# A change to a kernel

A Trainium2 kernel in raw Bass. Each change is traced through the code before it is run; then its result is given, and at the end why.

## The inputs

From the reference program:

~~~python
D_MODEL = 1024
BATCH = 1
SEQ = 256
DEPTH = 1
HEAD_DIM = 64
ATTN_HEADS = 8
ATTN_WIDTH = ATTN_HEADS * HEAD_DIM
ROPE_DIM = HEAD_DIM // 4
ROPE_THETA = 500000.0
DILATED_PATTERNS = ((128, 1), (512, 4), (2048, 16))
HG_HEADS = 4
HG_EXPAND = 128
HG_VDIM = 128
HG_KDIM = HG_HEADS * HG_EXPAND
HG_WIDTH = HG_HEADS * HG_VDIM
HG_CHUNK = 64
MIX_WIDTH = ATTN_WIDTH + HG_WIDTH
IN_SIZES = (ATTN_WIDTH, ATTN_WIDTH, ATTN_WIDTH, HG_KDIM, HG_KDIM, HG_WIDTH, HG_WIDTH)
IN_COLS = sum(IN_SIZES)
D_FF = 2816
EPS = 1e-6
NEG_INF = -1e30
DEPTH_2 = 2
CHUNK = 64
D_A = D_MODEL // 2
S5_H = 16
S5_G = D_A // S5_H
S5_P = 64
DT_MIN = 1e-3
DT_MAX = 1e-1
D_B = D_MODEL - D_A
POOL_WINDOWS = (2, 4, 8, 16)
POOL_GROUPS = len(POOL_WINDOWS)
POOL_C = D_B // POOL_GROUPS
SB_HEADS = 16
SB_HEAD_DIM = D_MODEL // SB_HEADS
SB_BLOCK = 128
N_EXPERTS = 16
N_EXPERT_GROUPS = 4
EXPERTS_PER_GROUP = N_EXPERTS // N_EXPERT_GROUPS
TOP_K = 2
D_EXPERT = 512
PLE_DIM = 256
LN_EPS = 1e-5
F32 = jnp.float32
def setup_inputs(seed=0):
    out = dict(first_inputs(seed))
    for name, value in second_inputs(seed + 1).items():
        if name != "x":
            out[name + "_2"] = value
    return out
def setup_inputs(seed=0):
    import zlib
    import numpy as np
    out = dict(_drawn_inputs(seed))
    spreads = {}
    factors = {'q_norm': 3.985,
     'k_norm': 4.227,
     's5_lambda_re_2': 64.0,
     's5_b_re_2': 3.438,
     'ffn2_norm': 3.438,
     's5_b_im_2': 6.584,
     's5_c_re_2': 2.778,
     's5_c_im_2': 3.234,
     'ln_ffn_g_2': 2.814,
     'ln_ffn_b_2': 2.954}
    for name, (base, spread) in spreads.items():
        noise = np.random.default_rng([zlib.crc32(name.encode()), seed]).standard_normal(out[name].shape)
        drawn = base * np.exp(spread * noise) if base else spread * noise
        out[name] = jnp.asarray(drawn.astype(out[name].dtype))
    for name, factor in factors.items():
        out[name] = (out[name] * factor).astype(out[name].dtype)
    return out
~~~

## The kernel

This version passes the check below. Parts that the changes do not touch are left out, as marked.

~~~python
from contextlib import ExitStack
import math
import numpy as np
import concourse.bass as bass
from concourse import mybir
from concourse.alu_op_type import AluOpType as ALU
F32 = mybir.dt.float32
I32 = mybir.dt.int32
F32R = mybir.dt.float32r
ACT = mybir.ActivationFunctionType
AX = mybir.AxisListType.X
T = 256
D = 1024
ALPHA = 4 ** 0.25
CAP = 64
# ... lines 16 to 21 stand in the diff
PARAMS = [("n1", 8), ("nm", 8), ("n2", 8), ("lb", 8), ("hgn", 1), ("qn", 64), ("kn", 64), ("lre", 16),
          ("lim", 16), ("ldt", 16), ("sd", 4), ("ps", 4), ("rb", 16), ("rw", 128), ("bre", 512), ("bim", 512)]
CONSTS = [("ident", 128), ("ones", 128), ("tri", 128), ("strict", 128), ("neg", 128), ("abias", 384),
          ("hgm", 128), ("seg", 256), ("cos", 16), ("sin", 16), ("invc", 64), ("lower", 16), ("iota", 64)]
def offsets(table):
    at, out = 0, {}
    for name, n in table:
        out[name] = (at, n)
        at += n
    return out, at
class Op:
    def __init__(self, eng, fn, after):
        self.eng, self.fn, self.after = eng, fn, after
# ... lines 35 to 38 left out
        self.flag, self.limit, self.ready = flag, limit, ready
# ... lines 40 to 42 left out
class Queues:
# ... lines 44 to 47 left out
    def put(self, eng, fn, *after):
        flat = []
        def add(x):
            if isinstance(x, (list, tuple)):
                for y in x:
                    add(y)
            elif x is not None:
                x.wanted = True
                flat.append(x)
        add(after)
        op = Op(eng, fn, flat)
        (self.main if eng == "sp" else self.q)[eng].append(op)
# ... lines 60 to 63 left out
    def split(self, flag, limit, ready):
        r = Arms(flag, limit, ready)
        ready.wanted = True
# ... lines 67 to 82 left out
    def number(self, sems):
        for eng, ops in self.main.items():
            n = 0
            def count(ops, n):
                for op in ops:
                    if op.sem is None and op.wanted:
                        n += 1
                        op.sem, op.value = sems[eng], n
                return n
            for op in ops:
                if isinstance(op, Arms):
                    each = [count(arm[eng], n) for arm in op.arms]
                    n = max(each)
                    op.pads[eng] = [(sems[eng], m, n - m) for m in each]
                    op.ends[eng].sem, op.ends[eng].value = sems[eng], n
                else:
                    n = count([op], n)
    def emit(self, eng, handle):
# ... lines 101 to 109 left out
        def run(ops, seen):
            for op in ops:
                if isinstance(op, Arms):
                    wait([op.ready], seen)
                    v = handle.value_load(op.flag, min_val=0, max_val=T)
                    with handle.If(v < op.limit):
                        arm(op, 0, dict(seen))
                    with handle.Else():
                        arm(op, 1, dict(seen))
# ... lines 119 to 123 left out
        def arm(op, which, seen):
            run(op.arms[which][eng], seen)
            sem, at, pad = op.pads[eng][which]
            if pad:
                handle.wait_ge(sem, at)
                handle.sem_inc(sem, pad)
        run(self.main[eng], {})
def build(nc, a):
    Q = Queues()
    ctx = ExitStack()
    with ctx:
        base = -(-nc.sbuf_base // 64) * 64
        mem = [0]
        def place(name, at, cols, dt=F32):
            return nc.alloc_sbuf_tensor_at(name, [128, cols], dt, offset=base + 4 * at)[:, :]
        def sb(name, cols, dt=F32):
            at = mem[0]
            mem[0] += -(-cols // 16) * 16
            return place(name, at, cols, dt)
# ... lines 143 to 145 left out
        whi, wlo = sb("whi", SPLIT * SCOLS, F32R), sb("wlo", SPLIT * SCOLS, F32R)
# ... lines 147 to 160 left out
        FB = 9728
        CS, CM = place("CS", rest, 8192), place("CM", rest + 8192, 1536)
        HS, HF = place("HS", rest + FB, 1024), place("HF", rest + FB + 1024, 1024)
        HTh, HTl = place("HTh", rest + FB + 2048, 1024, F32R), place("HTl", rest + FB + 3072, 1024, F32R)
        TMP = place("TMP", rest + FB + 4096, 2048)
        n_phase = [0]
        def phase(start=0):
            n_phase[0] += 1
            at, tag = [start], f"p{n_phase[0]}_"
            def carve(cols, dt=F32):
                at[0] += cols
                assert at[0] <= rest_cols, (at, rest_cols)
                return place(f"{tag}{at[0]}", rest + at[0] - cols, cols, dt)
            carve.at = at
            return carve
        banks = [ctx.enter_context(nc.psum_tensor(f"pb{i}", [128, 512], F32)) for i in range(8)]
        sems = {e: sem("e_" + e) for e in Q.ENGINES}
        raw_sem = [sem(f"raw{i}") for i in range(RAW)]
        hi_sem = [sem(f"hi{i}") for i in range(SPLIT)]
        lo_sem = [sem(f"lo{i}") for i in range(SPLIT)]
        used_sem = [sem(f"used{i}") for i in range(SPLIT)]
# ... lines 182 to 192 left out
        def small(n):
            at = small_at[0]
            small_at[0] += n
            assert small_at[0] <= 768
            return SM[:, at:at + n]
        def pe(fn, *after):
            return Q.put("pe", fn, *after)
        def act(fn, *after):
            return Q.put("act", fn, *after)
        def dve(fn, *after):
            return Q.put("dve", fn, *after)
        def pool(fn, *after):
            return Q.put("pool", fn, *after)
        n_misc = [0]
        def load(dst, src, *after, eng="act"):
            n_misc[0] += 1
            return Q.fixed(Q.put(eng, lambda e: e.dma_start(dst, src), *after), sem(f"d_m{n_misc[0]}"), 16, 16)
# ... lines 210 to 222 stand in the diff
        def queue_loads():
            for n, src in enumerate(plan):
                dst = raw[:, n % RAW * SCOLS:n % RAW * SCOLS + src.shape[-1]]
                free = Op("dve", None, [])
                if n >= RAW:
                    m = n - RAW
                    Q.fixed(free, lo_sem[m % SPLIT], m // SPLIT + 1)
                op = Q.put("sp", lambda e, dst=dst, src=src: e.dma_start(dst, src), free if n >= RAW else None)
                Q.fixed(op, raw_sem[n % RAW], 16 * (n // RAW + 1), 16)
                loaded.append(op)
        loaded = []
        def split_block():
            n = state["split"]
            state["split"] += 1
            cols, s, r = plan[n].shape[-1], n % SPLIT * SCOLS, n % RAW * SCOLS
# ... lines 238 to 249 stand in the diff
            def __init__(self, src):
                self.n = state["use"]
                state["use"] += 1
                assert plan[self.n].tensor.name == src.tensor.name and plan[self.n].offset == src.offset
                pump()
                assert self.n < state["split"]
                s, cols = self.n % SPLIT * SCOLS, src.shape[-1]
                self.ap = whi[:, s:s + cols], wlo[:, s:s + cols]
                self.here = split_done[self.n]
            def done(self, op):
                used[self.n] = Q.fixed(op, used_sem[self.n % SPLIT], self.n // SPLIT + 1)
# ... lines 261 to 263 left out
        bank_read = [[] for _ in range(8)]
        turn = [0]
        def bank(first=0):
            turn[0] += 1
            b = first + turn[0] % (8 - first)
            w = bank_read[b]
            bank_read[b] = []
            return b, w
# ... lines 272 to 277 left out
        def both(x, f):
            return [f(y) for y in x]
        def split2(dst, src, ready, free=None, scale=None):
            h, l = dst
            if scale is None:
                c = act(lambda e: e.copy(h, src), ready, free)
                return dve(lambda e: e.tensor_tensor(l, src, h.bitcast(F32), ALU.subtract), c)
            c = act(lambda e: e.activation(h, src, ACT.Copy, scale=scale), ready, free)
            return dve(lambda e: e.scalar_tensor_tensor(l, src, scale, h.bitcast(F32), ALU.mult, ALU.subtract), c)
# ... lines 287 to 289 left out
        rw_ready = split2((rwh, rwl), par("rw"), l_par)
        ident_split = act(lambda e: e.copy(identr, ident), l_con)
# ... lines 292 to 294 left out
        def transposes(src3, src_ready, weight, xt_read):
            out = []
            for kp in range(4):
                b, w = bank()
# ... lines 299 to 306 left out
                if weight is None:
                    r = split2([x[:, kp * 512:kp * 512 + 512] for x in (XTh, XTl)], P[:, :], t, xt_read)
                else:
                    for k in range(2):
                        i = 2 * kp + k
                        r = split2(both(XT3, lambda x: x[:, i, :]), P[:, k * 256:k * 256 + 256], [t, r] if k else t,
# ... lines 313 to 315 left out
                pump()
            return out
        def rms_transpose(x_ready, weight, xn_free, xt_read):
# ... lines 319 to 321 left out
                                                               ALU.mult, ALU.add, ss[:, t:t + 1]), x_ready, xn_free)
            s2 = dve(lambda e: e.tensor_scalar(rs, ss, 1.0 / D, 1e-6, ALU.mult, ALU.add), s1)
            s3 = act(lambda e: e.activation(rs, rs, ACT.Sqrt), s2)
            s4 = dve(lambda e: e.reciprocal(rs, rs), s3)
            for t in range(2):
# ... lines 327 to 337 stand in the diff
                W = blk.view(c=2)
                def go(e):
                    for c in range(2):
                        n = 2 * g + c
# ... lines 342 to 353 stand in the diff
                    n = 2 * g + c
                    blk = Block(w13[n])
                    b, w = bank(4)
                    P = banks[b]
                    def up(e, W=both(blk.ap, lambda x: x.rearrange("p (k c f) -> p k c f", k=8, c=2)), P=P):
                        for half in range(2):
                            for k in range(8):
                                i = mm3(e, P[:, half * 256:half * 256 + 256], both(W, lambda x: x[:, k, half, :]),
                                        both(XT3, lambda x: x[:, k, :]), k == 0, k == 7)
                        return i
                    u = pe(up, w, blk.here, xt_ready)
                    blk.done(u)
                    s = n % 4
                    hs, hf = HS[:, s * 256:s * 256 + 256], HF[:, s * 256:s * 256 + 256]
                    sl = act(lambda e, hs=hs, P=P: e.activation(hs, P[:, 0:256], ACT.Silu), u, hs_read[s])
                    if gates is not None:
                        gate, g_ready = gates(g // 2)
                        sl = pool(lambda e, hs=hs, gate=gate: e.tensor_tensor(hs, hs, gate, ALU.mult), sl, g_ready)
                    m = dve(lambda e, hs=hs, hf=hf, P=P: e.tensor_tensor(hf, hs, P[:, 256:512], ALU.mult),
# ... lines 373 to 384 stand in the diff
                x = X3[:, b // 2, (b % 2) * 512:(b % 2) * 512 + 512]
                if scale_x is None:
                    o = dve(lambda e, x=x, b=b: e.scalar_tensor_tensor(x, banks[b][:, :], scale_acc, x, ALU.mult,
                                                                       ALU.add), ready, x_ready)
                else:
# ... lines 390 to 394 left out
        def down_proj(src, lhs3, ready, first=0, kcount=8):
            free = [x for b in range(first, first + 4) for x in bank_read[b]]
            for g in range(kcount // 2):
                blk = Block(src[g])
                def go(e, g=g, W=blk.view(c=2)):
                    for c in range(2):
                        k = 2 * g + c
                        for t in range(2):
                            for h in range(2):
                                i = mm3(e, banks[first + 2 * t + h][:, :],
                                        both(lhs3, lambda x: x[:, k, t * 128:t * 128 + 128]),
                                        both(W, lambda x: x[:, c, h * 512:h * 512 + 512]), k == 0, k == kcount - 1)
# ... lines 407 to 409 left out
                pump()
            return d
        def proj_T(src, rhs3, ready, evac, kcount=8):
            for g in range(src.shape[0]):
                blk = Block(src[g])
                b, w = bank()
                P = banks[b]
                def go(e, W=blk.view(k=kcount), P=P):
                    for c in range(2):
                        for k in range(kcount):
                            i = mm3(e, P[:, c * 256:c * 256 + 256], both(W, lambda x: x[:, k, c * 128:c * 128 + 128]),
                                    both(rhs3, lambda x: x[:, k, :]), k == 0, k == kcount - 1)
# ... lines 422 to 425 left out
                pump()
            return d
        def proj_tok(src, ready, evac):
            b0, w0 = bank()
            b1, w1 = bank()
            ds = [None, None]
            for half in range(2):
                blk = Block(src[half])
                W = blk.view(k=4)
                for t, b in ((0, b0), (1, b1)):
                    def go(e, half=half, t=t, b=b, W=W):
                        for k in range(4):
                            i = mm3(e, banks[b][:, :], both(XT3, lambda x: x[:, 4 * half + k, t * 128:t * 128 + 128]),
                                    both(W, lambda x: x[:, k, :]), half == 0 and k == 0, half == 1 and k == 3)
                        return i
                    ds[t] = pe(go, blk.here, (w0, w1)[t] if half == 0 else None, ready)
                blk.done(ds[1])
                pump()
# ... lines 444 to 449 left out
        def tables(free):
# ... lines 451 to 498 left out
            while n < T:
# ... lines 500 to 534 left out
        plan_ffn(a["ffn1_w13"], a["ffn1_w2"], 11)
        plan_all(a["w_hf"], a["w_hq"], *(a["w_tok"][i] for i in range(5)), a["w_out"])
        plan_ffn(a["ffn2_w13"], a["ffn2_w2"], 11)
        plan_all(a["ab_in"])
        plan.append(a["pool_w"])
        plan.append(a["w_glu"])
        plan_all(a["ab_out"])
        for i in range(2):
            if i:
                plan_all(a["sb_q"], a["sb_k"], a["sb_v"][0], a["sb_v"][1], a["sb_out"])
# ... lines 545 to 551 stand in the diff
        d = ffn(a["ffn1_w13"], a["ffn1_w2"], 11, xt)
        x_ready = add_acc(None, 0.5, d)
        xt = rms_transpose(x_ready, par("nm"), xt, None)
        carve = phase()
        F, Gt, G, E1, E2 = (carve(1024) for _ in range(5))
        qk = [carve(1024), carve(1024)]
        V, HI, SHG = carve(1024), carve(1024), carve(1024)
        qkT = [carve(1024), carve(1024)]
        attS, ksT = G, F
        prev = carve(1536)
        NP = 3
        PB = [carve(384) for _ in range(NP)]
        PT = [carve(384) for _ in range(NP)]
# ... lines 565 to 570 left out
        proj_T(a["w_hf"], XT3, xt, evac_f)
# ... lines 572 to 657 left out
        for h in range(4):
            b, w = bank()
# ... lines 660 to 673 left out
            k = act(lambda e, h=h, P=P: e.copy(ksT[:, h * 256:h * 256 + 256], P[:, 256:512]), rd[-1])
# ... lines 675 to 677 left out
        for c in range(3):
            b, w = bank()
# ... lines 680 to 687 left out
            if c == 0:
                s = act(lambda e, P=P: e.copy(prev[:, 0:512], P[:, :]), t)
# ... lines 690 to 699 left out
        for tt in range(2):
            b, w = bank()
# ... lines 702 to 731 left out
        def rec_transposes():
            for hp in range(2):
                b, w = bank()
# ... lines 735 to 743 left out
                r = split2([x[:, (4 + 2 * hp) * 256:(6 + 2 * hp) * 256] for x in (XTh, XTl)], P[:, :], t, p_last,
# ... lines 745 to 749 left out
        for i in range(2):
            q3 = qk[i].rearrange("p (t d) -> p t d", t=2)
            for gp in range(2):
                b, w = bank()
# ... lines 754 to 762 left out
                r = act(lambda e, i=i, gp=gp, P=P: e.copy(qkT[i][:, gp * 512:gp * 512 + 512], P[:, :]), t)
# ... lines 764 to 770 left out
        def scores(h):
            r = slice((h % 2) * 64, (h % 2) * 64 + 64)
            hp = h // 2
            b, w = bank()
# ... lines 775 to 795 left out
        def turn_p(h, ready):
            p = PB[h % NP]
            b, w = bank()
# ... lines 799 to 805 left out
            r = act(lambda e: e.copy(PT[h % NP], P[:, 0:384]), t, pt_free[h % NP])
# ... lines 807 to 809 left out
        def pv(h, ready):
            if h % 2 == 0:
                pv_bank[0] = bank()
# ... lines 813 to 823 left out
            if h % 2:
                r = split2(both(XT3, lambda x: x[:, h // 2, :]), P[:, 0:256], t, p_last)
# ... lines 826 to 840 left out
        xt = rms_transpose(x_ready, par("n2"), None, None)
        d = ffn(a["ffn2_w13"], a["ffn2_w2"], 11, xt)
# ... lines 843 to 869 left out
        def state_space(xt):
            carve = phase(FB)
            uT, vT = XN[:, 0:1024], XN[:, 1024:2048]
            yh, yl = carve(1024, F32R), carve(1024, F32R)
            ygs = [x.rearrange("p (k t) -> p k t", k=4) for x in (yh, yl)]
            NB = 2
            at0 = carve.at[0]
            BU, PA, PBB, WW = ([carve(512) for _ in range(NB)] for _ in range(4))
# ... lines 878 to 884 left out
            def evac(g, P, d):
                dst = (uT, vT)[g // 2][:, (g % 2) * 512:(g % 2) * 512 + 512]
                got[g] = act(lambda e: e.copy(dst, P[:, :]), d)
                return [got[g]]
            p_last = proj_T(a["ab_in"], XT3, xt, evac)
# ... lines 890 to 905 left out
            lv = split2((yh, yl), vT, level)
# ... lines 907 to 909 left out
            for gp in range(2):
                b, w = bank()
                P = banks[b]
                def go(e, gp=gp, P=P):
                    for k in range(2):
                        g = 2 * gp + k
                        i = mm3(e, P[:, k * 256:k * 256 + 256], both(pw, lambda x: x[:, g, :]),
                                both(ygs, lambda x: x[:, g, :]), True, True)
                    return i
                t = pe(go, w, blk.here, lv)
                for k in range(2):
                    g = 2 * gp + k
                    r = split2(both(XT3, lambda x: x[:, 4 + g, :]), P[:, k * 256:k * 256 + 256], [t, r] if k else t,
# ... lines 923 to 926 left out
            pump()
# ... lines 928 to 930 left out
            free = [dict() for _ in range(NB)]
# ... lines 932 to 934 left out
            def first(j):
                q, r = j // 4, slice(32 * (j % 4), 32 * (j % 4) + 32)
                f = free[j % NB]
                b, w = bank()
# ... lines 939 to 946 left out
                cp = act(lambda e: e.copy(bu, P[:, :]), t, f.get("pe", bufs_free))
# ... lines 948 to 951 left out
                w1 = dve(lambda e: e.tensor_tensor(ww[:, 0:256], pA[:, 0:256], pA[:, 256:512], ALU.add), m1,
                         f.get("ww"))
                w2 = pool(lambda e: e.tensor_tensor(ww[:, 256:512], pB[:, 0:256], pB[:, 256:512], ALU.subtract),
# ... lines 955 to 957 left out
                z2 = dve(lambda e: e.tensor_tensor_scan(zz[:, 256:512], rj, ww[:, 256:512], 0.0, ALU.mult, ALU.add),
                         w2)
                f["ww"] = z2
                a1 = dve(lambda e: e.tensor_tensor(p1, zz, csj, ALU.mult), z2, w2)
# ... lines 962 to 965 left out
            def second(j, ready):
                q = j // 4
                if j % 4 == 0:
                    y_bank[0] = bank()
# ... lines 970 to 980 left out
                if j % 4 == 3:
# ... lines 982 to 985 left out
                    yg_done.append(split2(both(ygs, lambda x: x[:, q, :]), yg3[:, q, :], s))
            for j in range(17):
                if j < 16:
                    if y_bank[0] is not None and (turn[0] + 1) % 8 == y_bank[0][0]:
                        turn[0] += 1
# ... lines 991 to 998 left out
            cat_done = list(pool_done)
            for mp in range(2):
                b, w = bank()
                P = banks[b]
                def go(e, mp=mp, P=P):
                    for c in range(2):
                        m = 2 * mp + c
                        for k in range(4):
                            i = mm3(e, P[:, c * 256:c * 256 + 256], both(wg, lambda x: x[:, k, m * 128:m * 128 + 128]),
                                    both(ygs, lambda x: x[:, k, :]), k == 0, k == 3)
# ... lines 1009 to 1015 left out
                cat_done.append(split2([x[:, mp * 512:mp * 512 + 512] for x in (XTh, XTl)], dst, s))
            blk.done(t)
            pump()
            return down_proj(a["ab_out"], XT3, cat_done), cat_done
        def stick_breaking(xt):
            carve = phase()
            qT, kT, V = carve(2048), carve(2048), carve(2048)
            NB = 3
            ZS = [carve(384) for _ in range(NB)]
            EE = [carve(384) for _ in range(NB)]
            LL = [carve(384) for _ in range(NB)]
            WW = [carve(384) for _ in range(NB)]
# ... lines 1028 to 1039 left out
            proj_T(a["sb_q"], XT3, xt, evac_q)
            proj_T(a["sb_k"], XT3, xt, evac_k)
            for h in range(2):
                def evac_v(t, P, d, h=h):
                    r = act(lambda e: e.copy(V3[:, t, h * 512:h * 512 + 512], P[:, :]), d)
                    got["v"].append(r)
                    return [r]
                p_last = proj_tok(a["sb_v"][h], xt, evac_v)
# ... lines 1048 to 1053 left out
            def head_a(h):
                r, hp, i = slice((h % 2) * 64, (h % 2) * 64 + 64), h // 2, h % NB
                b, w = bank()
# ... lines 1057 to 1070 left out
            def head_b(h, ready):
                i = h % NB
                b, w = bank()
# ... lines 1074 to 1088 left out
            def head_c(h, ready):
                i, hv = h % NB, slice(h * 64, h * 64 + 64)
                if h % 2 == 0:
                    pvb[0] = bank()
# ... lines 1093 to 1101 left out
                if h % 2:
                    r = split2(both(XT3, lambda x: x[:, h // 2, :]), P[:, 0:256], t, p_last)
# ... lines 1104 to 1117 left out
        low = con("lower").rearrange("p (i j) -> p i j", i=4)
        def router(xt):
            carve = phase(2048)
            cmp1, cmp2 = carve(128), carve(128)
            b, w = bank()
            P = banks[b]
            rw2 = both((rwh, rwl), lambda x: x.rearrange("p (k e) -> p k e", k=8))
            def go(e):
                for t in range(2):
                    for k in range(8):
                        i = mm3(e, P[:, t * 16:t * 16 + 16], both(XT3, lambda x: x[:, k, t * 128:t * 128 + 128]),
                                both(rw2, lambda x: x[:, k, :]), k == 0, k == 7)
                return i
            t = pe(go, w, xt, rw_ready)
# ... lines 1132 to 1140 left out
            def ranks(v, groups, out, s):
                vj = v.unsqueeze(2).to_broadcast([128, groups, 4, 4])
                vi = v.unsqueeze(3).to_broadcast([128, groups, 4, 4])
                lw = low.unsqueeze(1).to_broadcast([128, groups, 4, 4])
                x, y = c1[:, 0:groups, :, :], c2[:, 0:groups, :, :]
# ... lines 1146 to 1163 left out
            b, w = bank()
# ... lines 1165 to 1167 left out
                    i = mm(e, P[:, 0:16], con("ones"), mask.rearrange("p (t e) -> p t e", t=2)[:, t, :], t == 0, t == 1)
                return i
            t = pe(go, w, gates_ready, l_con)
            s = dve(lambda e: e.tensor_reduce(wsum[:, 0:1], P[:, 0:16], AX, ALU.max), t, gates_ready)
            bank_read[b] = [s]
            return gates_ready, dve(lambda e: e.tensor_copy(flag, wsum[:, 0:1]), s)
# ... lines 1174 to 1179 stand in the diff
            def go(e):
                for t in range(2):
                    i = e.transpose(P[0:16, t * 128:t * 128 + 128], g3[:, t, :], ident)
                return i
            t = pe(go, w, gates_ready)
            gt_done = dve(lambda e: e.tensor_copy(gT[0:16, :], P[0:16, 0:256]), t, x_split[1], ple_done)
            bank_read[b] = [gt_done]
            ready = []
            for ep in range(8):
                b, w = bank(4)
# ... lines 1190 to 1192 left out
                        x = 2 * ep + k
                        i = mm(e, P[:, k * 256:k * 256 + 256], ident[0:16, x:x + 1].to_broadcast([16, 128]),
                               gT[0:16, :], True, True)
                    return i
                t = pe(go, w, gt_done)
                r = act(lambda e, ep=ep, P=P: e.copy(GG[:, 512 * ep:512 * ep + 512], P[:, :]), t, x_split[1],
# ... lines 1199 to 1205 stand in the diff
            carve(2048)
            Pm = carve(2048, F32R)
            SG = carve(4096, F32R)
            XG = [carve(2048, F32R) for _ in range(2)]
            PD = place(f"pairs{i}", rest + carve.at[0] - 2048, 4096, F32R)
            Y = carve(1024, F32R), carve(1024, F32R)
            S = [carve(512) for _ in range(2)]
            hs = [carve(128) for _ in range(2)]
            HP = [carve(256, F32R) for _ in range(2)]
            slot_gate = carve(16)
            mask2 = mask.rearrange("p (t e) -> p t e", t=2)
            b, w = bank(4)
# ... lines 1218 to 1228 left out
            oh = []
            for t in range(2):
                at = rank[:, 16 * t:16 * t + 16].unsqueeze(2).to_broadcast([128, 16, 64])
                oh.append(dve(lambda e, t=t, at=at: e.tensor_tensor(P4[:, t, :, :], iota, at, ALU.is_equal), s, ple_done))
            Pm3 = Pm.rearrange("p (t n) -> p t n", t=2)
            SG3 = SG.rearrange("p (x t) -> p x t", x=16)
            X2 = both(x_split[0], lambda x: x.rearrange("p (t d) -> p t d", t=2))
            XG5 = [x.rearrange("p (r k h n) -> p k r h n", r=2, k=8, h=2) for x in XG]
            xg_ready = {}
            PD3 = PD.rearrange("p (t x n) -> p t x n", t=2, x=16)
            PD5 = PD.rearrange("p (t x h n) -> p t x h n", t=2, x=16, h=2)
            pd = [eng(lambda e, t=t, copy=copy: copy(e)(PD5[:, t, :, :, :], P4[:, t, :, :].bitcast(F32).unsqueeze(2)
                                                        .to_broadcast([128, 16, 2, 64])), oh[t], ple_done)
                  for t, eng, copy in ((0, act, lambda e: e.copy), (1, dve, lambda e: e.tensor_copy))]
            def gather(e, P, p, ks):
                for n, k in enumerate(ks):
                    for t in range(2):
                        for x in range(2):
                            j = mm(e, P[:, n * 128:n * 128 + 128], X2[x][:, t, k * 128:k * 128 + 128],
                                   Pm3[:, t, p * 128:p * 128 + 128], t == 0 and x == 0, t == 1 and x == 1)
                return j
            def gathered(p, ks, P, ready):
                src = P.rearrange("p (k r n) -> p k r n", r=2, n=64)
                dst = [XG5[p % 2][:, ks[0]:ks[-1] + 1, :, x, :] for x in range(2)]
# ... lines 1253 to 1264 stand in the diff
                def go(e, q=q, P=banks[b]):
                    for k in range(2):
                        for t in range(2):
                            j = mm(e, P[:, k * 256 + t * 128:k * 256 + t * 128 + 128], PD3[:, t, 2 * q + k, :], identr,
                                   True, True)
                    return j
                t = pe(go, w, pd, ident_split)
                dst = SG[:, q * 512:q * 512 + 512]
                if q % 2:
                    c = act(lambda e, dst=dst, P=banks[b]: e.copy(dst, P[:, :]), t, ple_done)
                else:
                    c = dve(lambda e, dst=dst, P=banks[b]: e.tensor_copy(dst, P[:, :]), t, ple_done)
                bank_read[b] = [c]
                sg_ready.append(c)
            b, w = bank(4)
            def go(e, P=banks[b]):
                for x in range(16):
                    for t in range(2):
                        j = mm(e, P[:, x * 16:x * 16 + 16], PD3[:, t, x, :].bitcast(F32), gat[:, 16 * t:16 * t + 16],
                               t == 0, t == 1)
                return j
# ... lines 1286 to 1291 stand in the diff
            def up(g, c, w):
                blk = Block(w13[2 * g + c])
                p, r = g // 4, g // 2 % 2
                P = banks[6 + g % 2]
                W = blk.view(k=8)
                def go(e):
                    for k in range(8):
                        rows = XG[p % 2][:, (8 * r + k) * 128:(8 * r + k) * 128 + 128]
                        mm(e, P[:, c * 256:c * 256 + 256], rows, W[0][:, k, :], k == 0, False)
                        j = mm(e, P[:, c * 256:c * 256 + 256], rows, W[1][:, k, :], False, k == 7)
                    return j
                u = pe(go, w, blk.here, xg_ready[p])
                blk.done(u)
# ... lines 1305 to 1330 stand in the diff
                def go(e):
                    for c in range(2):
                        for h in range(2):
                            for x in range(2):
                                j = mm(e, banks[4 + h][:, :], HP[g % 2][:, c * 128:c * 128 + 128],
                                       W[x][:, c, h * 512:h * 512 + 512], g % 2 == 0 and c == 0 and x == 0,
                                       g % 2 == 1 and c == 1 and x == 1)
                    return j
                d = pe(go, blk.here, h_ready[g], y_ready[-1] if g % 2 == 0 else None)
                blk.done(d)
                if g % 2:
                    x = g // 2
                    y_ready.append([split2([y[:, h * 512:h * 512 + 512] for y in Y], banks[4 + h][:, :], d,
                                           [sg_ready, spread_at[0]], slot_gate[:, x:x + 1]) for h in range(2)])
            def spread(x):
                def go(e):
                    for t in range(2):
                        for h in range(2):
                            for y in range(2):
                                j = mm(e, banks[2 * t + h][:, :], SG3[:, x, t * 128:t * 128 + 128],
# ... lines 1351 to 1369 stand in the diff
            p3 = bp.view(k=2)
            d2 = down_proj(a["ple_proj"][i], p3, [bp.here], 4, 2)
            out = []
            for b in range(4):
                dst = ple[:, b * 512:b * 512 + 512]
                s = act(lambda e, b=b, dst=dst: e.activation(dst, banks[b][:, :], ACT.Sigmoid), d1)
                bank_read[b] = [s]
                m = dve(lambda e, b=b, dst=dst: e.tensor_tensor(dst, dst, banks[4 + b][:, :], ALU.mult), s, d2)
                bank_read[4 + b] = [m]
                x = X3[:, b // 2, (b % 2) * 512:(b % 2) * 512 + 512]
                out.append(dve(lambda e, x=x, dst=dst: e.scalar_tensor_tensor(x, x, ALPHA, dst, ALU.mult, ALU.add), m))
            bp.done(m)
            pump()
# ... lines 1383 to 1389 stand in the diff
            after = dict(state)
            Q.enter(arms, 1)
            state.update(kept[0])
            for x in (used, split_done):
                x.clear()
# ... lines 1395 to 1408 stand in the diff
            if i == 0:
                d, xn_free = state_space(xt)
            else:
                d, xn_free = stick_breaking(xt), x_ready
            x_ready = add_acc(ALPHA, None, d, xt)
            x_ready = layer_norm(2 * i, x_ready, xn_free)
            XL = place(f"x_low{i}", rest, 2048, F32R)
            xt = transposes(X3, x_ready, None, None)
            gates_ready, flag_ready = router(xt)
# ... lines 1418 to 1426 stand in the diff
        Q.fixed(Q.put("sp", lambda e: e.dma_start(a["out"], X3), x_ready), s_out, 16, 16)
        Q.number(sems)
        block = ctx.enter_context(nc.Block())
        @block.sync
        def _(e):
# ... lines 1432 to 1470 left out
def _layout(inp):
# ... lines 1472 to 1480 left out
    def ffn(w1, w3):
        n = w1.shape[1] // 128
        return np.stack([cols(w, 128).reshape(n, 128, 8, 128) for w in (w1, w3)], axis=3).reshape(n, 128, 2048)
# ... lines 1484 to 1511 left out
    for n in ("ffn1", "ffn2"):
        o[n + "_w13"] = ffn(x[n + "_w1"][0], x[n + "_w3"][0])
# ... lines 1514 to 1531 left out
    o["moe_w13"] = np.stack([np.concatenate([ffn(x["moe_w1_2"][i, e], x["moe_w3_2"][i, e]) for e in range(16)])
                             for i in range(2)])
    o["moe_w2"] = np.stack([np.concatenate([rows(x["moe_w2_2"][i, e], 2) for e in range(16)]) for i in range(2)])
# ... lines 1535 to 1547 left out
~~~

## The check

Each version is built for the chip and then run in the instruction-level simulator with its race detector on. The run must end, and the outputs must be finite and agree with the reference within bounds. A version can fail by a data race, a semaphore race, a deadlock, NaN or inf, wrong values, a read of memory that it has not written, or a refusal by the build. The simulator fills memory that was never written with NaN and refuses most reads of bytes that still belong to an earlier tile. The race detector takes semaphore waits and drains, with what follows from them, as order. Queue order serves between TensorE's matmuls and transposes, except in the row-tile case below; on another engine it does not order a compute instruction's write after an earlier compute instruction's read, whatever the distance. It also counts as data races, when nothing orders them, two engines on one PSUM bank and 32-partition quadrant, reads included; two matmuls from different row tiles of one tiling mode into one bank and quadrant; and two Pool instructions in which different Q7 cores both read or both write the same 16 partitions, the cores being counted from each operand's start partition. A wait on an engine's compute instruction covers its earlier compute instructions. Most reads of SBUF or PSUM bytes last written under another tensor's name are refused, padding included.

## Change 1, to the kernel above

~~~diff
--- before.py
+++ after.py
@@ -16,6 +16,7 @@
 RAW = 4
 SPLIT = 4
 AHEAD = 2
+SHARE = 2
 SCOLS = 2048
 TWO_PI = 2 * math.pi
 MAGIC = 1.5 * 2.0 ** 23
@@ -210,13 +211,19 @@
         plan = []
         state = {"split": 0, "use": 0}
         split_done, used = {}, {}
-        pool_turn, pool_share = [0], [0]
-        def plan_ffn(w13, w2, groups):
+        ahead = [SPLIT]
+        slow = set()
+        def plan_ffn(w13, w2, groups, lag=1, share=0):
+            def plan_w2(g):
+                if share and g % share == share - 1:
+                    slow.add(len(plan))
+                plan.append(w2[g])
             for g in range(groups):
                 plan.extend([w13[2 * g], w13[2 * g + 1]])
-                if g:
-                    plan.append(w2[g - 1])
-            plan.append(w2[groups - 1])
+                if g >= lag:
+                    plan_w2(g - lag)
+            for g in range(groups - lag, groups):
+                plan_w2(g)
         def plan_all(*srcs):
             for x in srcs:
                 plan.extend(x[i] for i in range(x.shape[0]))
@@ -238,12 +245,11 @@
             x, h, l = raw[:, r:r + cols], whi[:, s:s + cols], wlo[:, s:s + cols]
             c = act(lambda e: e.copy(h, x), loaded[n], used.get(n - SPLIT))
             Q.fixed(c, hi_sem[n % SPLIT], n // SPLIT + 1)
-            pool_turn[0] += 1
-            eng = pool if pool_share[0] and pool_turn[0] % pool_share[0] == 0 else dve
+            eng = pool if n in slow else dve
             c = eng(lambda e: e.tensor_tensor(l, x, h.bitcast(F32), ALU.subtract), c)
             split_done[n] = Q.fixed(c, lo_sem[n % SPLIT], n // SPLIT + 1)
-        def pump():
-            while state["split"] < min(len(plan), state["use"] + AHEAD) and (
+        def pump(more=0):
+            while state["split"] < min(len(plan), state["use"] + ahead[0] + more) and (
                     state["split"] < SPLIT or state["split"] - SPLIT in used):
                 split_block()
         class Block:
@@ -327,11 +333,13 @@
                 ready.append(dve(lambda e, t=t: e.tensor_scalar(XN3[:, t, :], X3[:, t, :], rs[:, t:t + 1], None,
                                                                 ALU.mult), s4))
             return transposes(XN3, ready, weight, xt_read)
-        hs_read, hf_read, ht_read = [None] * 4, [None] * 4, [None] * 4
-        def ffn(w13, w2, groups, xt_ready, gates=None):
+        hs_read, hf_read = [None] * 4, [None] * 4
+        def ffn(w13, w2, groups, xt_ready, gates=None, lag=1, HT=(HTh, HTl), first_read=None):
             acc_free = [x for b in range(4) for x in bank_read[b]]
             total = 2 * groups
-            hTs = both((HTh, HTl), lambda x: x.rearrange("p (s t) -> p s t", s=4))
+            slots = 2 * lag + 2
+            hTs = both(HT, lambda x: x.rearrange("p (s t) -> p s t", s=slots))
+            ht_read = [first_read] * slots
             ready = {}
             def down(g):
                 blk = Block(w2[g])
@@ -342,12 +350,12 @@
                         for t in range(2):
                             for h in range(2):
                                 i = mm3(e, banks[2 * t + h][:, :],
-                                        both(hTs, lambda x: x[:, n % 4, t * 128:t * 128 + 128]),
+                                        both(hTs, lambda x: x[:, n % slots, t * 128:t * 128 + 128]),
                                         both(W, lambda x: x[:, c, h * 512:h * 512 + 512]), n == 0, n == total - 1)
                     return i
                 d = pe(go, ready[2 * g], ready[2 * g + 1], blk.here, acc_free if g == 0 else None)
                 blk.done(d)
-                ht_read[2 * g % 4] = ht_read[(2 * g + 1) % 4] = d
+                ht_read[2 * g % slots] = ht_read[(2 * g + 1) % slots] = d
                 return d
             for g in range(groups):
                 for c in range(2):
@@ -373,12 +381,15 @@
                             sl, hf_read[s])
                     hs_read[s] = m
                     bank_read[b] = [m]
-                    ready[n] = hf_read[s] = split2(both(hTs, lambda x: x[:, s, :]), hf, m, ht_read[s])
+                    ready[n] = hf_read[s] = split2(both(hTs, lambda x: x[:, n % slots, :]), hf, m, ht_read[n % slots])
                     pump()
-                if g:
-                    d = down(g - 1)
+                if g >= lag:
+                    down(g - lag)
                     pump()
-            return down(groups - 1)
+            for g in range(groups - lag, groups):
+                d = down(g)
+                pump()
+            return d
         def add_acc(scale_x, scale_acc, ready, x_ready=None):
             out = []
             for b in range(4):
@@ -545,7 +556,7 @@
             plan_all(a["ple_gate"][i])
             plan.append(a["p"][i])
             plan_all(a["ple_proj"][i])
-            plan_ffn(a["moe_w13"][i], a["moe_w2"][i], 32)
+            plan_ffn(a["moe_w13"][i], a["moe_w2"][i], 32, 2, SHARE)
         queue_loads()
         x_ready = [l_x]
         xt = rms_transpose(x_ready, par("n1"), None, None)
@@ -1174,6 +1185,8 @@
         def dense_experts(i, xt, gates_ready, x_split, ple_done):
             carve = phase()
             GG, gT = carve(4096), carve(256)
+            HT = carve(1536, F32R), carve(1536, F32R)
+            assert carve.at[0] <= FB
             b, w = bank(4)
             P = banks[b]
             g3 = gat.rearrange("p (t e) -> p t e", t=2)
@@ -1199,7 +1212,8 @@
                         ple_done)
                 bank_read[b] = [r]
                 ready.append(r)
-            ffn(a["moe_w13"][i], a["moe_w2"][i], 32, xt, lambda x: (GG[:, 256 * x:256 * x + 256], ready[x // 2]))
+            ffn(a["moe_w13"][i], a["moe_w2"][i], 32, xt, lambda x: (GG[:, 256 * x:256 * x + 256], ready[x // 2]),
+                2, HT, ple_done)
         def sparse_experts(i, gates_ready, x_split, ple_done):
             w13, w2 = a["moe_w13"][i], a["moe_w2"][i]
             carve = phase()
@@ -1253,12 +1267,14 @@
                 c = act(lambda e: e.copy(dst[0], src), ready)
                 return c, lambda *after: xg_ready.setdefault(p, []).append(dve(lambda e: e.tensor_tensor(
                     dst[1], src, dst[0].bitcast(F32), ALU.subtract), c, *after))
+            def gather_first(p, ks):
+                b, w = bank(4)
+                P = banks[b][:, 0:128 * len(ks)]
+                t = pe(lambda e: gather(e, P, p, ks), w, oh, x_split[1])
+                gathered(p, ks, P, t)[1]()
+                bank_read[b] = [xg_ready[p][-1]]
             for half in range(2):
-                b, w = bank(4)
-                ks = range(4 * half, 4 * half + 4)
-                t = pe(lambda e, P=banks[b], ks=ks: gather(e, P, 0, ks), w, oh, x_split[1])
-                gathered(0, ks, banks[b][:, :], t)[1]()
-                bank_read[b] = [xg_ready[0][-1]]
+                gather_first(0, range(4 * half, 4 * half + 4))
             sg_ready = []
             for q in range(8):
                 b, w = bank(4)
@@ -1286,6 +1302,7 @@
             t = pe(go, w, pd)
             sg_ready.append(dve(lambda e, P=banks[b]: e.tensor_copy(slot_gate, P[:, 0:256:17]), t, ple_done))
             bank_read[b] = [sg_ready[-1]]
+            gather_first(1, range(2))
             acc_free = [x for b in range(4) for x in bank_read[b]]
             y_ready = [[x for b in (4, 5) for x in bank_read[b]]]
             h_ready, spread_at = {}, [None]
@@ -1305,26 +1322,27 @@
                 return u
             def fold(g, copied):
                 P = banks[6 + g % 2]
-                ks = range(2 * (g % 4), 2 * (g % 4) + 2)
-                more = g < 28
+                p, part = (g + 1) // 4 + 1, (g + 1) % 4
+                ks = range(2 * part, 2 * part + 2)
+                more = p < 8
                 def go(e):
                     for v in range(2):
                         for c in range(2):
                             j = mm(e, P[:, (2 * v + c) * 64:(2 * v + c) * 64 + 64],
                                    S[g % 2][:, (2 * c + v) * 128:(2 * c + v) * 128 + 128], ident2, True, True)
-                    return gather(e, P[:, 256:512], g // 4 + 1, ks) if more else j
+                    return gather(e, P[:, 256:512], p, ks) if more else j
                 f = pe(go, copied, id2_ready)
                 x = hs[g % 2]
                 c = s = act(lambda e: e.activation(x, P[:, 0:128], ACT.Silu), f)
                 if more:
-                    c, low = gathered(g // 4 + 1, ks, P[:, 256:512], f)
+                    c, low = gathered(p, ks, P[:, 256:512], f)
                 m = dve(lambda e: e.tensor_tensor(x, x, P[:, 128:256], ALU.mult), s, c)
                 bank_read[6 + g % 2] = [m]
                 parts = HP[g % 2].rearrange("p (c h n) -> p h c n", c=2, h=2)
                 h_ready[g] = split2((parts[:, 0, :, :], parts[:, 1, :, :]), x.rearrange("p (c n) -> p c n", c=2), m)
                 if more:
                     low()
-                    bank_read[6 + g % 2].append(xg_ready[g // 4 + 1][-1])
+                    bank_read[6 + g % 2].append(xg_ready[p][-1])
             def down(g):
                 blk = Block(w2[g])
                 W = blk.view(c=2)
@@ -1351,19 +1369,23 @@
                                        Y[y][:, h * 512:h * 512 + 512], x == 0 and y == 0, x == 15 and y == 1)
                     return j
                 spread_at[0] = pe(go, y_ready[x + 1], acc_free if x == 0 else None)
-            for g in range(32):
-                b = 6 + g % 2
-                w, bank_read[b] = bank_read[b], []
-                up(g, 0, w)
-                u = up(g, 1, None)
-                copied = act(lambda e, g=g: e.copy(S[g % 2], banks[6 + g % 2][:, :]), u)
-                if g:
-                    down(g - 1)
-                if g % 2 and g > 1:
-                    spread(g // 2 - 1)
-                fold(g, copied)
-            down(31)
+            copied = {}
+            for g in range(34):
+                if g < 32:
+                    b = 6 + g % 2
+                    w, bank_read[b] = bank_read[b], []
+                    up(g, 0, w)
+                if 1 <= g <= 32:
+                    fold(g - 1, copied[g - 1])
+                if g < 32:
+                    u = up(g, 1, None)
+                    copied[g] = act(lambda e, g=g: e.copy(S[g % 2], banks[6 + g % 2][:, :]), u)
+                if g >= 2:
+                    down(g - 2)
+                if g % 2 == 0 and g >= 4:
+                    spread(g // 2 - 2)
             spread(15)
+            pump(SPLIT)
         def ple_term(i, ple, xt):
             d1 = down_proj(a["ple_gate"][i], XT3, xt, 0)
             bp = Block(a["p"][i])
@@ -1383,7 +1405,7 @@
             return out
         def experts(i, xt, gates_ready, flag_ready, x_split, ple_done):
             arms = Q.split(flag[0:1, 0:1], CAP + 1, flag_ready)
-            kept = dict(state), dict(used), dict(split_done), [list(x) for x in bank_read], list(turn), list(pool_turn)
+            kept = dict(state), dict(used), dict(split_done), [list(x) for x in bank_read], list(turn)
             Q.enter(arms, 0)
             sparse_experts(i, gates_ready, x_split, ple_done)
             last = state["use"] - 1
@@ -1395,14 +1417,14 @@
             used.update(kept[1])
             split_done.update(kept[2])
             bank_read[:] = kept[3]
-            turn[:], pool_turn[:] = kept[4], kept[5]
-            hs_read[:], hf_read[:], ht_read[:] = [ple_done] * 4, [ple_done] * 4, [ple_done] * 4
+            turn[:] = kept[4]
+            hs_read[:], hf_read[:] = [ple_done] * 4, [ple_done] * 4
             dense_experts(i, xt, gates_ready, x_split, ple_done)
-            pump()
+            pump(SPLIT)
             assert state == after, (state, after)
             ends = list(Q.leave(arms).values()) + [used[last]]
             bank_read[:] = [ends] * 8
-            hs_read[:], hf_read[:], ht_read[:] = [None] * 4, [None] * 4, [None] * 4
+            hs_read[:], hf_read[:] = [None] * 4, [None] * 4
             return ends
         for i in range(2):
             xt = transposes(X3, x_ready, None, None)
@@ -1418,9 +1440,9 @@
             x_split = (XNr, XL), split2((XNr, XL), Xs, x_ready)
             ple = place(f"ple{i}", rest + 2048 + 256, 2048)
             ple_done = ple_term(i, ple, [xt, x_split[1]])
-            pool_share[0] = 4
+            ahead[0] = AHEAD
             ends = experts(i, xt, gates_ready, flag_ready, x_split, ple_done)
-            pool_share[0] = 0
+            ahead[0] = SPLIT
             x_ready = add_acc(None, 1.0, ends)
             x_ready = layer_norm(2 * i + 1, x_ready, ends)
         s_out = sem("d_out")
~~~

### Trace

1. Hunks in order.
 - Constants: `SHARE = 2`.
 - Planner: `plan_ffn` gains `lag` and `share`. `ahead=[4]` and the set `slow` replace `pool_turn`/`pool_share`.
 - `split_block`: the engine is chosen by plan index. `pump(more)` uses `ahead[0] + more`.
 - `ffn`: `lag`, `HT`, `first_read`; `2*lag+2` hT slots; a per-call `ht_read`; a tail loop of `down`.
 - MoE plan: lag 2, share 2.
 - `dense_experts`: two new HT tiles of 1536 columns.
 - `sparse_experts`: `gather_first`, an early gather of part 0 of pair 1, a shifted `fold` mapping, and a three-stage loop over 34 trips touching XG, S, hs, HP, Y and banks 0 to 7; a final `pump(SPLIT)`.
 - `experts`: `kept` shortened, `pump(SPLIT)`, fewer resets; `ahead[0]` is switched around the call.

2. Does block use match the plan? With lag 2 the plan is w13[0..3], w13[4], w13[5], w2[0], w13[6], w13[7], w2[1], and so on to w13[62], w13[63], w2[29], w2[30], w2[31].
 Sparse trip g takes `up(g,0)`, `up(g,1)`, `down(g-2)`. Trip 2 gives w13[4], w13[5], w2[0]; trip 31 gives w2[29]; trips 32 and 33 give w2[30] and w2[31]. `fold` and `spread` take no block.
 Dense: `if g >= lag: down(g - lag)`, then the tail `range(30, 32)`. Both match. For lag 1 the tail is `down(groups-1)`, the old order.

3. Can `ahead` of 4 overrun the four split slots? `state["split"] - SPLIT in used` caps split at four past the oldest unused block, and the act copy waits `used.get(n - SPLIT)`. That op was put earlier, so the in-order queues meet no cycle. At start, `split < SPLIT` admits splits 0 to 3, and `queue_loads()` comes before the first transposes.
 At each arm's end every block is used, so `pump(SPLIT)` (limit use+6) stops at use+4 or at the plan's end. Both arms agree, and `assert state == after` holds.

4. Can lo_sem be met by increments out of order, now that odd w2 blocks go to pool? Split n+4 begins with an act copy waiting for the use of n, and that use waited `split_done[n]`. Increments of one lo_sem are therefore ordered whichever engine makes them. `n in slow` depends only on the index, so both arms give each split to the same engine. Pool touches only SBUF (raw, whi, wlo), which is legal, and always starts at partition 0, so the core split is the same each time.

5. Dense HT. Carve ends: GG 4096, gT 4352, HT 5888 and 7424, under FB = 9728. Six slots of 256 make 1536.
 For n = 6 (g = 3), slot 0 waits `ht_read[0]`, set by down(0) in trip 2. For n = 8, slot 2 waits down(1) from trip 3. For n = 62 (g = 31), slot 2 waits down(28), put in trip 30.
 The first six writes wait `ple_done`. `ple` ends at rest+4352, exactly where HT begins. Older tenants of those columns (mixer tiles, the previous layer's expert tiles) feed the X that ple_done follows. Each slot is written under the HT name before `down` reads it.

6. Does a fresh `ht_read = [None] * 4` expose ffn2 to ffn1's readers of HTh? The first write of ffn2 follows `m`, `u` and `xt_ready`. That x passed through `add_acc(None, 0.5, d)` with d the last `down` of ffn1, and a wait on it covers the earlier PE instructions. Ordered by data.

7. Gather mapping. `p, part = (g + 1) // 4 + 1, (g + 1) % 4`. Part 0 of pair 1 comes from `gather_first(1, range(2))`; fold(0), fold(1), fold(2) give parts 1, 2, 3. fold(2) runs in trip 3, so `xg_ready[1]` has four entries when trip 4 calls `up(4,0)`. fold(3) to fold(6) make pair 2 before trip 8; fold(26) makes part 3 of pair 7 in trip 27; fold(27) has p = 8 and `more` is false.
 In the early gather two k values fill 256 PSUM columns, and the rearrange with r=2, n=64 gives k=2, matching `ks[0]:ks[-1]+1`.

8. Is XG overwritten while `up` reads it? fold(3) writes XG[0] in trip 4, between up(4,0) and up(4,1), which read XG[1]. The last reader of XG[0] is up(3,1). The act copy waits `f`, later on the same PE queue, and the Trainium skill says matmuls start and complete in program order. The first write to XG[1] follows a PE op waiting `oh`, which waits `ple_done`.

9. Banks 6 and 7. Trip g takes bank 6+g%2; its `bank_read` was set by fold(g-2) in trip g-1. `m` waits both act reads `s` and `c`, and `low` follows `m` on DVE. fold(g-1) between the two halves of `up` uses the other bank. f(g) writes after `copied[g]` has read. No two engines meet on a bank.
 The early gather's bank is one of 4 to 7. Its reader is recorded before `y_ready` captures banks 4 and 5, and trips 0 and 1 take the lists of 6 and 7.

10. S, hs and HP have two slots with a deeper pipeline. S[g%2] is rewritten by `copied[g]` after up(g,1), which PE runs after fold(g-2) of trip g-1.
 For hs: at g = 29, fold(27) recorded only `[m]`, with no `low`. Can silu(29) overwrite hs[1] while the DVE part of fold(27)'s split still reads it? fold(29) is in trip 30; down(27), in trip 29, waits `h_ready[27]`, that DVE part. f(29) follows down(27) on PE, and silu waits f(29). Closed.
 HP closes likewise: down(g-2) is in trip g, fold(g) in trip g+1.

11. Y and the accumulators. down(2x+1) is in trip 2x+3 and its splits wait spread(x-1) from trip 2x+2. spread(x) in trip 2x+4 waits `y_ready[x + 1]`. down(2x+2), in that same trip, waits `y_ready[-1]`, the splits that read banks 4 and 5. Trip 32 issues spread(14); spread(15) follows down(31). `x == 0` and `x == 15` still open and close the sum in banks 0 to 3.

12. Arm exit. The bodies of `Q.leave` and `wait` are left out. The added prefetch ops carry fixed semaphores with equal counts in both arms; the last PE op of the sparse arm is still spread(15), and `used[last]` names down(31) in both. The printed lines show no lost wait.

13. The riskiest new access is the rewrite of hs and HP after fold 27, where the bank list no longer covers the split. `d = pe(go, blk.here, h_ready[g], ...)`, queued before the later fold, closes it. No fault was found; the forecast is a pass, with the unseen arm exit as the remaining doubt.

Verdict before the run: it passes the check (chance of passing: 86 in 100).

### Result

The version passed the check.

## Why change 1 passed

A near version read memory that it had not written, or went out of bounds:

~~~text
RuntimeError: Attempt to read data for sbuf tensor p4_12288_111 (id: 68) accessed memory that's potentially conflicting with
  - pairs0_112 (line 139, 
~~~

From that version to this one (the hunks that bear on the fault; one other is left out):

~~~diff
--- before.py
+++ after.py
@@ -1268,10 +1268,12 @@
                 return c, lambda *after: xg_ready.setdefault(p, []).append(dve(lambda e: e.tensor_tensor(
                     dst[1], src, dst[0].bitcast(F32), ALU.subtract), c, *after))
+            def gather_first(p, ks):
+                b, w = bank(4)
+                P = banks[b][:, 0:128 * len(ks)]
+                t = pe(lambda e: gather(e, P, p, ks), w, oh, x_split[1])
+                gathered(p, ks, P, t)[1]()
+                bank_read[b] = [xg_ready[p][-1]]
             for half in range(2):
-                b, w = bank(4)
-                ks = range(4 * half, 4 * half + 4)
-                t = pe(lambda e, P=banks[b], ks=ks: gather(e, P, 0, ks), w, oh, x_split[1])
-                gathered(0, ks, banks[b][:, :], t)[1]()
-                bank_read[b] = [xg_ready[0][-1]]
+                gather_first(0, range(4 * half, 4 * half + 4))
             sg_ready = []
             for q in range(8):
@@ -1301,4 +1303,5 @@
             sg_ready.append(dve(lambda e, P=banks[b]: e.tensor_copy(slot_gate, P[:, 0:256:17]), t, ple_done))
             bank_read[b] = [sg_ready[-1]]
+            gather_first(1, range(2))
             acc_free = [x for b in range(4) for x in bank_read[b]]
             y_ready = [[x for b in (4, 5) for x in bank_read[b]]]
@@ -1320,6 +1323,7 @@
             def fold(g, copied):
                 P = banks[6 + g % 2]
-                ks = range(2 * (g % 4), 2 * (g % 4) + 2)
-                more = g < 28
+                p, part = (g + 1) // 4 + 1, (g + 1) % 4
+                ks = range(2 * part, 2 * part + 2)
+                more = p < 8
                 def go(e):
                     for v in range(2):
@@ -1327,10 +1331,10 @@
                             j = mm(e, P[:, (2 * v + c) * 64:(2 * v + c) * 64 + 64],
                                    S[g % 2][:, (2 * c + v) * 128:(2 * c + v) * 128 + 128], ident2, True, True)
-                    return gather(e, P[:, 256:512], g // 4 + 1, ks) if more else j
+                    return gather(e, P[:, 256:512], p, ks) if more else j
                 f = pe(go, copied, id2_ready)
                 x = hs[g % 2]
                 c = s = act(lambda e: e.activation(x, P[:, 0:128], ACT.Silu), f)
                 if more:
-                    c, low = gathered(g // 4 + 1, ks, P[:, 256:512], f)
+                    c, low = gathered(p, ks, P[:, 256:512], f)
                 m = dve(lambda e: e.tensor_tensor(x, x, P[:, 128:256], ALU.mult), s, c)
                 bank_read[6 + g % 2] = [m]
@@ -1339,5 +1343,5 @@
                 if more:
                     low()
-                    bank_read[6 + g % 2].append(xg_ready[g // 4 + 1][-1])
+                    bank_read[6 + g % 2].append(xg_ready[p][-1])
             def down(g):
                 blk = Block(w2[g])
~~~

The weakest place is the moved `fold`. In the 34-trip loop `fold(g - 1, copied[g - 1])` stands after `up(g, 0, w)`, so whatever `fold(3)` gathers is queued after `up(4,0)` has read all eight k rows of `XG[1]`.

The mapping `p, part = (g + 1) // 4 + 1, (g + 1) % 4` keeps this right. `fold(0)` to `fold(2)` supply parts 1 to 3 of pair 1 by trip 3, and `gather_first(1, range(2))` supplies part 0.

The near version kept `g // 4 + 1` and `g % 4`, so part 3 (k = 6, 7) came from `fold(3)`, too late. The carve ends are 2048, 4096, 8192, 10240 and 12288, so `p4_12288_111` is `XG[1]`, columns 10240 to 12288. `PD`, named `pairs0`, covers 10240 to 14336, hence the conflict in the message. The exact read is likely `up(4,0)`; the message does not print it.

The alias also fixes where the early gather may stand. It comes after the slot-gate matmuls, the last readers of `PD3`, on the same PE queue; the Trainium skill says matmuls complete in program order, and its act copy waits that gather.

The deciding rule, that most reads of bytes last written under another tensor's name are refused, comes from the check and the message.

On a chip. No chip run of this version is shown, and a pass in the simulator leaves that open.

The trace in hindsight. The forecast was right. Step 7 decided it: `xg_ready[1]` has four entries when trip 4 begins, which recounts correctly and is exactly what the near version lacked.

One gap remains: step 8 justifies the first write to `XG[1]` by `oh` and `ple_done` only, without seeing that `PD` occupies the same columns. The order after the `PD3` readers closes that. Step 13 ranked hs and HP as riskiest, while the near run failed at XG.

Step 12 rested on the left-out `Q.leave` and `wait`; the pass settles that doubt for the simulator only, and only for the arms that this run took.

To carry over. When a software pipeline moves a producer after the first consumer of the next group, recount which trip supplies each part, and check which tile aliases the buffer before placing an earlier first write.
